# A change to a kernel

A Trainium2 kernel in Tile. Each change is traced through the code before it is run; then its result is given, and at the end why.

## The inputs

From the reference program:

~~~python
D_MODEL = 2048
BATCH = 1
SEQ = 512
DEPTH = 1
Q_BLOCK = 128
HEAD_WIDTH = 128
MLA_HEADS = (D_MODEL // 2) // HEAD_WIDTH
MLA_NOPE_DIM = 128
MLA_ROPE_DIM = 64
MLA_V_DIM = 128
MLA_QK_DIM = MLA_NOPE_DIM + MLA_ROPE_DIM
MLA_Q_RANK = 768
MLA_KV_RANK = 512
MLA_WIDTH = MLA_HEADS * MLA_V_DIM
FOX_HEADS = (D_MODEL // 2) // HEAD_WIDTH
FOX_HEAD_DIM = HEAD_WIDTH
FOX_WIDTH = FOX_HEADS * FOX_HEAD_DIM
D_MIX = MLA_WIDTH + FOX_WIDTH
ROPE_THETA = 10000.0
NORM_EPS = 1e-6
IN_SPLITS = (MLA_Q_RANK, MLA_KV_RANK, MLA_ROPE_DIM, MLA_WIDTH,
             FOX_WIDTH, FOX_WIDTH, FOX_WIDTH, FOX_HEADS, FOX_WIDTH)
D_IN = (MLA_Q_RANK + MLA_KV_RANK + MLA_ROPE_DIM + MLA_WIDTH
        + 4 * FOX_WIDTH + FOX_HEADS)
kernel_name = "hybrid_mla_fox_parallel_heads"
_drawn_inputs = setup_inputs
def setup_inputs(seed: int = 0) -> dict:
    key = jax.random.key(seed)
    ks = jax.random.split(key, 12)
    f32 = jnp.float32
    x = jax.random.normal(ks[0], (BATCH, SEQ, D_MODEL), f32)
    offsets = jax.random.randint(ks[1], (BATCH, 1), 0, 1024, dtype=jnp.int32)
    positions = jnp.arange(SEQ, dtype=jnp.int32)[None, :] + offsets
    g_pre = 1.0 + 0.02 * jax.random.normal(ks[2], (DEPTH, D_MODEL), f32)
    w_in = jax.random.normal(ks[3], (DEPTH, D_MODEL, D_IN), f32) * D_MODEL ** -0.5
    g_q_latent = 1.0 + 0.02 * jax.random.normal(ks[4], (DEPTH, MLA_Q_RANK), f32)
    w_uq = jax.random.normal(ks[5], (DEPTH, MLA_Q_RANK, MLA_HEADS * MLA_QK_DIM), f32) * MLA_Q_RANK ** -0.5
    g_kv_latent = 1.0 + 0.02 * jax.random.normal(ks[6], (DEPTH, MLA_KV_RANK), f32)
    w_ukv = jax.random.normal(ks[7], (DEPTH, MLA_KV_RANK, MLA_HEADS * (MLA_NOPE_DIM + MLA_V_DIM)), f32) * MLA_KV_RANK ** -0.5
    b_forget = 3.0 + 0.1 * jax.random.normal(ks[8], (DEPTH, FOX_HEADS), f32)
    w_out = jax.random.normal(ks[9], (DEPTH, D_MIX, D_MODEL), f32) * D_MIX ** -0.5
    g_post = 1.0 + 0.02 * jax.random.normal(ks[10], (DEPTH, D_MODEL), f32)
    return {"x": x, "positions": positions, "g_pre": g_pre, "w_in": w_in,
            "g_q_latent": g_q_latent, "w_uq": w_uq, "g_kv_latent": g_kv_latent,
            "w_ukv": w_ukv, "b_forget": b_forget, "w_out": w_out, "g_post": g_post}
def setup_inputs(seed=0):
    import zlib
    import numpy as np
    out = dict(_drawn_inputs(seed))
    spreads = {}
    factors = {'g_q_latent': 8.0, 'g_kv_latent': 7.141, 'g_post': 34.294, 'b_forget': 64.0}
    for name, (base, spread) in spreads.items():
        noise = np.random.default_rng([zlib.crc32(name.encode()), seed]).standard_normal(out[name].shape)
        drawn = base * np.exp(spread * noise) if base else spread * noise
        out[name] = __import__('jax').numpy.asarray(drawn.astype(out[name].dtype))
    for name, factor in factors.items():
        out[name] = (out[name] * factor).astype(out[name].dtype)
    return out
~~~

## The kernel

This version passes the check below. Parts that the changes do not touch are left out, as marked.

~~~python
import math
from collections import deque
from contextlib import ExitStack
import numpy as np
import concourse.bass as bass
import concourse.tile as tile
from concourse import mybir
from concourse._compat import with_exitstack
from concourse.masks import make_causal_mask, make_identity
F32 = mybir.dt.float32
F32R = mybir.dt.float32r
I32 = mybir.dt.int32
# ... lines 13 to 15 left out
P = 128
D = 2048
S = 512
NT = S // P
# ... lines 20 to 23 left out
QK = NOPE + ROPE
QR, KVR = 768, 512
EPS = 1e-6
# ... lines 27 to 36 left out
SC_M = QK**-0.5
# ... lines 38 to 44 left out
def split_const(c, bits, n):
    out = []
    for _ in range(n - 1):
# ... lines 48 to 71 left out
):
    nc = tc.nc
    pe, act, dve, pool = nc.tensor, nc.scalar, nc.vector, nc.gpsimd
    cst = ctx.enter_context(tc.tile_pool(name="cst", bufs=1))
    sp = ctx.enter_context(tc.tile_pool(name="sp", bufs=NSLOT))
    wp = ctx.enter_context(tc.tile_pool(name="wp", bufs=3))
# ... lines 78 to 85 left out
    def slot(name, dt=F32, shape=(P, 2, S)):
# ... lines 87 to 91 left out
    def att_bank(name):
        return bank("at", name, 3)
    def tmp(name, n=S):
        return tp.tile([P, n], F32, tag="t", name=name)
    def split(src, name, scale=None, first=0):
        both = slot(name, F32R)
        hi, lo = both[:, 0, :], both[:, 1, :]
        split_into(hi[:, first:], lo[:, first:], src[:, first:], scale)
        return hi, lo
    def whole_block(wholes, i, src, scale=None):
        to = wholes[:, i // 4, i % 4 * P : (i % 4 + 1) * P]
        if scale is None:
            act.copy(to, src[:, :P])
        else:
            act.mul(to, src[:, :P], scale)
        return to
    def in_order(*instructions):
        for i in instructions:
            tc.keep_in_program_order(i)
    def split_into(hi, lo, src, scale=None, pin=False):
        if scale is None:
            a = act.copy(hi, src)
            b = dve.tensor_tensor(out=lo, in0=src, in1=hi.bitcast(F32), op=ALU.subtract)
            if pin:
                in_order(a, b)
        else:
            act.mul(hi, src, scale)
            dve.scalar_tensor_tensor(
                out=lo, in0=src, scalar=scale, in1=hi.bitcast(F32), op0=ALU.mult, op1=ALU.subtract
# ... lines 121 to 125 left out
    def newton_rsqrt(y, v, t):
        dve.tensor_tensor(out=t, in0=y, in1=v, op=ALU.mult)
        dve.tensor_tensor(out=t, in0=t, in1=y, op=ALU.mult)
        dve.tensor_scalar(out=t, in0=t, scalar1=-0.5, scalar2=1.5, op0=ALU.mult, op1=ALU.add)
        dve.tensor_tensor(out=y, in0=y, in1=t, op=ALU.mult)
    warm = cst.tile([P, P], F32, name="warm")
    dve.memset(warm, 0.0)
    wb = att_bank("warm")
# ... lines 134 to 137 left out
    gains = cst.tile([NK, P], F32, name="gains")
# ... lines 139 to 152 left out
    ident = cst.tile([P, P], F32, name="ident")
    make_identity(nc, ident)
    rows_mask = cst.tile([P, S], F32, name="mask")
# ... lines 156 to 158 left out
    ones_r = cst.tile([P, P], F32R, name="ones")
    ones = ones_r.bitcast(F32)
    pool.memset(ones, 1.0)
    small = cst.tile([P, 2], F32, name="small")
    half, dummy = small[:, 0:1], small[:, 1:2]
    chunks = []
    def add_chunks(w, cols, nk, per, width, first_k=0, single=0):
        first = len(chunks)
        k = 0
        while k < nk:
            n = min(1 if k < single else per, nk - k)
            chunks.append((w, cols, first_k + k, n, width))
# ... lines 171 to 177 left out
            return deep[0].tile([P, 1024], F32, tag="raw", name=f"raw{i}", bufs=DEEP)
# ... lines 179 to 181 left out
            return vr.tile([P, 1024], F32, tag="raw", name=f"raw{i}", bufs=2)
        pool = more[0] if more and (i - more[1]) % 6 < 3 else wp
        return pool.tile([P, 1024], F32, tag="raw", name=f"raw{i}", bufs=3)
    def load(i, small=None):
        w, cols, k, n, width = chunks[i]
# ... lines 187 to 205 left out
        v = raw[:, : n * width].rearrange("p (k c) -> p k c", k=n)
        for at, off, cnt in cols:
# ... lines 208 to 217 left out
    def divide(i):
        w, cols, k, n, width = chunks[i]
        m = n * width
        join(i)
        raw = raws.pop(i)
# ... lines 223 to 252 left out
    def add_step(n, mark):
        if n > 0:
            to, _, second = bg[n - 1]
            for a, b in alike(to, second):
                pool.dma_start(a, b, accum_op=ALU.add)
        if 0 <= n < len(bg):
            to, first, _ = bg[n]
# ... lines 260 to 263 left out
    def sum_blocks(g, block, late, width=512, nj=4):
        n = 2 * width
# ... lines 266 to 311 left out
    fox = [{} for _ in range(4)]
# ... lines 313 to 330 left out
    mla = [{} for _ in range(4)]
# ... lines 332 to 379 left out
    gcol = cst.tile([P, NK + 10], F32, name="gcol")
    def make_gcol(rows, lo, n):
        pt = att_bank(f"gt{lo}")
# ... lines 383 to 392 left out
    act.mul(half, ones[:, 0:1], math.pi / 2)
# ... lines 394 to 400 left out
    ssq = cst.tile([P, NT, 8], F32, name="ssq")
    def x_turn(k, meanwhile=None):
        pt = att_bank(f"xt{k}")
# ... lines 404 to 414 left out
    rcol = cst.tile([P, NT], F32, name="rcol")
    rrow = tb.tile([P, S], F32, name="rrow")
    def make_rcol():
        v = cst.tile([P, NT], F32, name="v_pre")
        dve.tensor_reduce(out=v, in_=ssq, op=ALU.add, axis=AX.X)
        dve.tensor_scalar(out=v, in0=v, scalar1=1.0 / D, scalar2=EPS, op0=ALU.mult, op1=ALU.add)
        t = cst.tile([P, NT], F32, name="t_pre")
        act.sqrt(t, v)
        dve.reciprocal(rcol, t)
        newton_rsqrt(rcol, v, t)
    def diagonals(y, name):
        yh, yl = (cst.tile([P, NT], F32R, name=f"{name}{s}") for s in "hl")
        split_into(yh, yl, y)
        dh, dl = (tp.tile([P, S], F32R, tag="t", name=f"{name}d{s}") for s in "hl")
        for i in range(NT):
            c = slice(i * P, (i + 1) * P)
            act.mul(dh[:, c], ident, yh[:, i : i + 1].bitcast(F32))
            dve.tensor_scalar(
                out=dl[:, c], in0=ident, scalar1=yl[:, i : i + 1].bitcast(F32), scalar2=None, op0=ALU.mult
            )
        return dh, dl
    def make_row(out, name, dh, dl):
        pb = att_bank(name)
        pe.matmul(pb, ones_r, dh, start=True, stop=False)
        pe.matmul(pb, ones_r, dl, start=False, stop=True)
        dve.tensor_copy(out, pb)
    todo = deque()
    def pump(n=1):
        for _ in range(n):
# ... lines 444 to 454 left out
            state["tiles"] += 1
            wide = 0 <= state["step"] < len(bg) and bg[state["step"]][0].shape[1] > 1024
            pace = state["pace"] * (1 + wide)
            if state["tiles"] >= pace:
                state["tiles"] -= pace
# ... lines 460 to 472 left out
    def piece_of(banks, t, width):
        if len(banks) == NT:
            return banks[t][:, :width], True
        return banks[t // 2][:, (t % 2) * 256 : (t % 2) * 256 + 256], t % 2 == 0
    def proj_first(rng, banks):
# ... lines 478 to 481 left out
        for i in rng:
            hi, lo = chunk(i, ahead=0)
            n = chunks[i][4]
            for j in range(chunks[i][3]):
                tss = [slice(t * P, (t + 1) * P) for t in range(NT)]
                if k < 4:
                    terms = [(hh, hi), (hl, hi), (hh, lo)]
                    steps = [(m, t) for m in range(3) for t in range(NT)]
                else:
                    terms = [(hh, hi), (hh, lo), (hl, hi)]
                    steps = [(m, t) for t in range(NT) for m in range(3)]
                for at, (m, t) in enumerate(steps):
# ... lines 494 to 508 left out
                for _ in range(3 if k > 2 and k % 2 else 2):
# ... lines 510 to 515 left out
    class Head:
# ... lines 517 to 522 left out
        def scores(self, b):
            n = (b + 1) * P
            nn = n
            s = att_bank(f"s{self.name}{b}")
# ... lines 527 to 530 left out
            else:
                for kind, (qh, ql), (kh, kl) in zip(("nope", "rope"), self.q, self.k):
# ... lines 533 to 542 left out
            dve.tensor_tensor_reduce(
                out=to, in0=src, in1=row, scale=-1.0, scalar=-NEG, op0=ALU.add, op1=ALU.min,
# ... lines 545 to 547 left out
            if self.fox is None:
                unit = nqcol[:, b : b + 1]
                act.mul(st[:, 0:1], st[:, 0:1], qcol[:, b : b + 1])
            act.activation(p, p, AF.Exp, bias=st[:, 0:1], scale=unit, accum_out=st[:, 1:2])
            dve.reciprocal(st[:, 2:3], st[:, 1:2])
            dve.tensor_scalar(out=p, in0=p, scalar1=st[:, 2:3], scalar2=None, op0=ALU.mult)
            self.p[b] = p
        def flip(self, kb):
            n0 = kb * P
            pt = att_bank(f"pt{self.name}{kb}")
# ... lines 558 to 568 left out
        def values(self, kb):
            if kb == 0:
                self.acc = bank("pv", f"pv{self.name}", 1)
            o = self.acc[:, kb * P :]
            if kb == NT - 1:
                pe.matmul(o, self.v[kb], self.pt[kb], start=False, stop=True, skip_group_check=True)
            else:
                mm3(o, *self.v[kb], *self.pt[kb], kb == 0, False, skip_group_check=True)
            self.pt[kb] = None
            if kb == NT - 1:
                self.o = self.gate()
                dve.tensor_tensor(out=self.o, in0=self.acc, in1=self.o, op=ALU.mult)
# ... lines 581 to 585 left out
    def enqueue_values(hs):
        steps = [(h, kb) for h in hs for kb in range(NT)]
        for i in range(len(steps) + 1):
            if i < len(steps):
                h, kb = steps[i]
                todo.append(lambda h=h, kb=kb: h.flip(kb))
            if i > 0:
                h, kb = steps[i - 1]
                todo.append(lambda h=h, kb=kb: h.values(kb))
    def gate_of(o, g, name):
        t = tmp(f"gh{name}")
        dve.scalar_tensor_tensor(out=t, in0=o, scalar=0.5, in1=rrow, op0=ALU.mult, op1=ALU.mult)
        act.activation(g, t, AF.Tanh)
        dve.scalar_tensor_tensor(out=g, in0=g, scalar=1.0, in1=t, op0=ALU.add, op1=ALU.mult)
        return g
    bcol = cst.tile([P, 1], F32, name="bcol")
# ... lines 602 to 607 left out
    def forget_parts(o):
        r = tmp("rft")
        n = ROPE + NH
        for t in range(NT):
            c = slice(t * n, t * n + NH), slice(t * n + NH, (t + 1) * n)
            for a, b in ((c[0].start, L4), (c[0].start + ROPE, KL)):
                m = ROPE if b < KL else NH
                dve.tensor_scalar(
                    out=r[:, a : a + m], in0=o[t][:, b : b + m], scalar1=rcol[:, t : t + 1], scalar2=None,
                    op0=ALU.mult,
                )
        return r
    def forget_sums(r):
# ... lines 621 to 623 left out
        def rows():
            pool.memset(zrow, 0.0)
            pt = att_bank("rf")
# ... lines 627 to 629 left out
        def number(to, src, a, op, b=None, op2=None):
# ... lines 631 to 643 left out
        return [
            rows,
            number(z, rf[R, :], bcol[R, :], ALU.add),
            both(u, z, -1.0, z, ALU.mult, ALU.min),
# ... lines 648 to 652 left out
            lambda: dve.reciprocal(d, d),
            two(ln, ln, d, ALU.mult),
            two(ln, ln, u, ALU.mult),
            number(d, w, 0.0, ALU.is_equal),
            two(d, d, u, ALU.mult),
            two(ln, ln, d, ALU.add),
            both(z, z, 0.0, ln, ALU.min, ALU.subtract),
            number(z, z, -1.0, ALU.mult),
# ... lines 661 to 667 left out
    def forget_keys(both, first):
        full, less = (both[:, i, :].rearrange("p (b c) -> p b c", b=NT) for i in range(2))
        for to, src in ((first, 0), (less[:, 3, :], 1), (less[:, 2, :], 2), (full[:, 3, :], 3)):
            in_order(dve.tensor_tensor(out=to, in0=full[:, src, :], in1=mask, op=ALU.add))
# ... lines 672 to 674 left out
    def rotary_tables():
        ifc = cst.tile([P, 2], F32, name="ifc")
# ... lines 677 to 679 left out
        steps = []
        r = pi.bitcast(F32)
        def names():
# ... lines 683 to 685 left out
            in_order(dve.tensor_copy(n1, pi))
            dve.tensor_scalar(out=r, in0=n1, scalar1=ifc[:, 0:1], scalar2=None, op0=ALU.mult)
        n1 = n2 = None
        steps.append(names)
        def turns(which, c):
            def step():
                n = (n1, n2)[which]
                dve.tensor_scalar(out=n, in0=r, scalar1=1.0 / c, scalar2=RND, op0=ALU.mult, op1=ALU.add)
                dve.tensor_scalar(out=n, in0=n, scalar1=-RND, scalar2=None, op0=ALU.add)
            steps.append(step)
        def take(which, parts):
            for c in parts:
                steps.append(
                    lambda c=c: dve.scalar_tensor_tensor(
                        out=r, in0=(n1, n2)[which], scalar=-c, in1=r, op0=ALU.mult, op1=ALU.add
# ... lines 701 to 710 left out
        def sines():
            lim = 3.1415925
            dve.tensor_scalar(out=r, in0=r, scalar1=lim, scalar2=-lim, op0=ALU.min, op1=ALU.max)
            act.activation(sinT, r, AF.Sin, scale=ifc[:, 1:2])
            dve.scalar_tensor_tensor(out=n1, in0=r, scalar=-1.0, in1=r, op0=ALU.mult, op1=ALU.max)
            act.activation(cosT, n1, AF.Sin, scale=-1.0, bias=half)
        steps.append(sines)
        return steps
    def rotate(src, rows, scale, name):
        a, b = tmp(f"ra{name}"), tmp(f"rb{name}")
        dve.scalar_tensor_tensor(
            out=a[:rows, :], in0=src[:rows, :], scalar=scale, in1=cosT[:rows, :], op0=ALU.mult, op1=ALU.mult
        )
        for r in range(0, rows, 32):
            o = r ^ 32
            dve.scalar_tensor_tensor(
                out=b[o : o + 32, :], in0=src[r : r + 32, :], scalar=scale, in1=sinT[r : r + 32, :],
                op0=ALU.mult, op1=ALU.mult,
# ... lines 729 to 731 left out
    def operand_steps(of, j, pair, names, raw_of, place):
        a = {}
        raw = {}
# ... lines 735 to 747 left out
        steps = []
        for n in names:
            if n == "sums":
                steps += [
# ... lines 752 to 760 left out
            else:
                steps.append(lambda n=n: part(n))
        return steps
# ... lines 764 to 768 left out
    def away_steps(of, j, pair, plain=(), keep=None):
# ... lines 770 to 809 left out
    def along(a, b):
        return [lambda x=x, y=y: (x(), y()) for x, y in zip(a, b)]
# ... lines 812 to 817 left out
    def product(name, g, parts, o, first, last, rate=1, at=None, held=0, side=(), turned=False):
        side = deque(side)
        kk = 0
        def step(j, kk, t, hi, lo):
            if not turned:
                mm3(
                    o[t], *parts(kk, t), hi[:, j, :], lo[:, j, :], first and kk == 0, last and kk == 7,
                    skip_group_check=True,
                )
                return
            for f in range(2):
                c = slice((2 * t + f) * P, (2 * t + f + 1) * P)
                mm3(
                    o[t][:, f * HALF : (f + 1) * HALF], hi[:, j, c], lo[:, j, c], *parts(kk),
                    first and kk == 0 and f == 0, last and kk == 7, skip_group_check=True,
# ... lines 833 to 865 left out
    def fox_q(p):
# ... lines 867 to 870 left out
        for i in range(2):
            t = tmp(f"fqt{p}{i}")
            dve.scalar_tensor_tensor(out=t, in0=qb[i], scalar=SC_F, in1=rrow, op0=ALU.mult, op1=ALU.mult)
# ... lines 874 to 876 left out
    def fox_k(p, wholes):
# ... lines 878 to 880 left out
        for i in range(2):
            t = tmp(f"fkt{p}{i}")
            dve.tensor_tensor(out=t, in0=kb[i], in1=rrow, op=ALU.mult)
# ... lines 884 to 896 left out
    def values_into(tiles, cols, parts, pin=False):
# ... lines 898 to 901 left out
        if pin:
            in_order(last)
    def values_of(name):
        tiles = v_tiles.pop(name)
# ... lines 906 to 931 left out
    hcol, ncol, rneg = (cst.tile([P, NT], F32, name=n) for n in ("hcol", "ncol", "rneg"))
    def scaled(to, o, t0, add, op=ALU.add, col=hcol):
        for t in range(2):
            dve.scalar_tensor_tensor(
                out=to[:, t, :], in0=o[t], scalar=col[:, t0 + t : t0 + t + 1], in1=add[:, t, :], op0=ALU.mult, op1=op
            )
    def scaled_copy(to, o, t0, col=hcol):
# ... lines 939 to 942 left out
    def load_v(pair, both):
        in_order(nc.sync.dma_start(both, v_away[pair].rearrange("p (t c) -> p t c", t=NT)))
        return both
    def split_v(pair, both):
        tiles = v_pair(f"fv{pair}")
# ... lines 948 to 970 left out
    act.mul(hcol, rcol, 0.5)
    act.mul(ncol, rcol, -0.5)
    act.mul(rneg, rcol, -1.0)
# ... lines 974 to 979 left out
    dg = diagonals(rcol, "rrow")
# ... lines 981 to 984 left out
    fox_g(0, [att_bank("fg00"), bank("pv", "fg01", 1)])
# ... lines 986 to 993 left out
    pa, pb = v_block("vpa"), v_block("vpb")
    scaled_copy(pa, A, 0, rcol)
    scaled_copy(pb, A, 2, rcol)
# ... lines 997 to 1003 left out
    scaled_copy(c11, A, 0, rcol)
# ... lines 1005 to 1010 left out
    G = two_of(att_bank, "vg")
    product("g5", "v", operand("g5", "m"), G, True, True)
    c22 = v_block("vc22")
    scaled(c22, G, 2, pb, ALU.subtract, rcol)
# ... lines 1015 to 1020 left out
    scaled(c12, G, 0, pa, ALU.subtract, rcol)
# ... lines 1022 to 1026 left out
    product("q6", "v", operand("q6", "m"), C, True, True)
    scaled(c12, C, 0, c12, col=rcol)
    v_out(c12, 0, 1)
    todo.extend([*f7, *d7[:2]])
    B = two_of(proj_bank, "vp4")
    product("p4", "v", x_block(1, 2), B, True, True)
    drain()
    c21 = v_block("vc21")
    scaled(c21, B, 2, pb, col=rcol)
    product("g7", "v", operand("g7", "m"), C, False, True, side=d7[2:])
    c22, c22_sum = slot("vo22"), c22
    scaled(c22, C, 2, c22_sum, col=rcol)
    v_out(c22, 1, 1)
    c21, c21_sum = slot("vo21"), c21
    scaled(c21, C, 2, c21_sum, col=rneg)
    v_out(c21, 1, 0)
    keys = [load_keys(6 + i, wholes) for i in range(2)]
    seconds.clear()
    v_room.close()
    pp = heads_room.enter_context(tc.tile_pool(name="pp", bufs=2, reuse_waits="tile"))
    set_pace(4.9)
    wait(2)
    heads = None
    for p in range(4):
        if p:
            q, wholes = fox_q(p)
            drain()
            keys = [load_keys(2 * (3 - p) + i, wholes) for i in range(2)]
            vt = load_v(3 - p, v_slot(3 - p))
            enqueue_values(heads)
            todo.insert(10, split_v(3 - p, vt))
            k = fox_k(p, wholes)
            keys = [forget_keys(*a) for a in keys]
            drain()
        else:
            keys = [forget_keys(*a) for a in keys]
            vt = v_slot(3)
            later = split_v(3, vt)
        if p == 2:
            nc.sync.dma_start(gains[0:6, :], g_q.rearrange("o (k p) -> (o k) p", p=P))
            nc.sync.dma_start(gains[6:10, :], g_kv.rearrange("o (k p) -> (o k) p", p=P))
            make_gcol(gains, NK, 10)
        vs = values_of(f"fv{3 - p}")
        heads = []
        for i in range(2):
            h = 2 * (3 - p) + i
            heads.append(
                Head(
                    f"f{h}", [q[i]], [k[i]],
                    vs[i],
                    lambda h=h: gates[h],
                    [tuple(wholes[:, 0, c * P : (c + 1) * P] for c in (i, 2 + i))], keys[i],
                )
            )
        enqueue_scores(heads, 1)
        if p == 0:
            todo.insert(12, lambda vt=vt: load_v(3, vt))
            todo.append(later)
    l4 = slot("l4b", shape=(P, NT, L4))
    nc.sync.dma_start(l4, l4_away.rearrange("p (t c) -> p t c", t=NT))
    todo.append(rotary_key)
    fox_g(3, two_of(proj_bank, "fg3"))
    o_of.extend(gate_slots[p] for p in (3, 2, 1, 0))
    enqueue_values(heads)
    LAT = (("q", (0, 1, 2, 3, 4, 5), QR), ("k", (8, 9, 6, 7), KVR))
    raws_of = [slot("lat4")]
    accs = slot("ls")
    rcol2 = cst.tile([P, NT], F32, name="rcol2")
    dve.tensor_tensor(out=rcol2, in0=rcol, in1=rcol, op=ALU.mult)
    def raw(i):
        return raws_of[(i // 2 + 1) % 5][:, i % 2, :]
    def latent(i, o):
        j = int(i >= 6)
        acc, first = accs[:, j, :], i == LAT[j][1][0]
        dst = acc if first else tmp(f"lq{i}")
        act.square(dst, o)
        if i >= 8:
            act.copy(raw(i), o)
        if not first:
            dve.tensor_tensor(out=acc, in0=acc, in1=dst, op=ALU.add)
# ... lines 1107 to 1132 stand in the diff
    def latent_part(i):
        j = int(i >= 6)
        if j == 0:
            latents[i] = split(raw(i), f"ln{i}", gcol[:, NK + i : NK + i + 1])
            return
        dve.scalar_tensor_tensor(
            out=raw(i), in0=raw(i), scalar=gcol[:, NK + i : NK + i + 1], in1=accs[:, j, :],
            op0=ALU.mult, op1=ALU.mult,
        )
        latents[i] = split(raw(i), f"ln{i}")
    lb = [proj_bank(f"l4{i}") for i in range(2)]
    for i in range(2):
        for t in range(NT):
            pe.transpose(lb[i][:, t * P : (t + 1) * P], l4[:, t, i * P : (i + 1) * P], ident)
        latent(8 + i, lb[i])
    gm = []
    def x_wide(half, tokens):
        ts = slice(tokens * P, tokens * P + HALF)
        return lambda kk: (hh[8 * half + kk][:, ts], hl[8 * half + kk][:, ts])
    def sums_wide(n):
        return lambda kk: [oper[n, "m"][kk // 2][:, x, kk % 2, :] for x in range(2)]
    def lat_block(f, half):
        return [raws_of[1 + 2 * f + t][:, :, half * HALF : (half + 1) * HALF] for t in range(2)]
    def fold(a):
        return a.rearrange("p (f c) -> p f c", f=2)
    def lat_sum(to, o, add, op=ALU.add):
        for t in range(2):
            dve.tensor_tensor(out=to[t], in0=fold(o[t]), in1=add[t], op=op)
    def lat_less(to, o):
        for t in range(2):
            dve.tensor_tensor(out=to[t], in0=to[t], in1=fold(o[t]), op=ALU.subtract)
    def gate(f, top, bottom):
        if f % 2 == 0:
            o_of.append(slot(f"gm{f // 2}"))
        g = o_of[-1][:, f % 2, :]
        pt = att_bank(f"gmt{f}")
        c = slice(f % 4 * P, (f % 4 + 1) * P)
        for t in range(NT):
            pe.transpose(pt[:, t * P : (t + 1) * P], (top, bottom)[t // 2][:, t % 2, c], ident)
        act.activation(g, pt, AF.Tanh)
        dve.scalar_tensor_tensor(out=g, in0=g, scalar=1.0, in1=pt, op0=ALU.add, op1=ALU.mult)
        gm.append(g)
    set_pace(1000)
    A, A2 = ([proj_bank(f"g{n}{t}") for t in range(2)] for n in "lm")
    product("p1", "l", x_wide(0, 0), A, True, True, 2, turned=True)
    drain()
    heads_room.close()
    room = ctx.enter_context(ExitStack())
    deep.extend(
        [
            room.enter_context(tc.tile_pool(name="rw", bufs=DEEP, reuse_waits="tile")),
            state["loaded"], prods["g3", "m"][-1] + 1,
        ]
    )
    seconds.extend([deep[0], EXTRA])
    for j in (1, 0):
        todo.append(
            lambda j=j: todo.extendleft(
                reversed(away_steps("o", j, (o_of[K1[j]], o_of[K2[j]]), ("a11", "a12", "a22")))
            )
        )
    pl = slot("lp")
    for t in range(2):
        act.copy(pl[:, t, :], A[t])
    pl = [fold(pl[:, t, :]) for t in range(2)]
    product("p1", "m", x_block(0, 0), A2, True, True)
    pa, pb = slot("gpa"), slot("gpb")
    scaled_copy(pa, A2, 0)
    scaled_copy(pb, A2, 2)
    f3, f5, f6, f7 = (fetches(n, "m") for n in ("g3", "g5", "q6", "g7"))
    d3, d5, d6, d7 = (divisions(n, "m") for n in ("g3", "g5", "q6", "g7"))
    product("p2", "l", x_wide(1, 0), A, False, True, side=f6, turned=True)
    raws_of += [slot(f"lat{i}") for i in range(2)]
    for t, to in enumerate(lat_block(0, 0)):
        act.copy(to, fold(A[t]))
    B = [att_bank(f"gbl{t}") for t in range(2)]
    product("p4", "l", x_wide(1, 2), B, True, True, turned=True)
    lat_sum(lat_block(0, 1), B, pl)
    product("p2", "m", x_block(1, 0), A2, False, True, side=along(d6, f5))
    c11 = slot("gc11")
    scaled_copy(c11, A2, 0)
    B2 = [proj_bank(f"gbm{t}") for t in range(2)]
    product("p4", "m", x_block(1, 2), B2, True, True, side=f7[:2])
    c21 = slot("gc21")
    scaled(c21, B2, 2, pb)
    drain()
    C, G2 = [att_bank(f"gcl{t}") for t in range(2)], [proj_bank(f"gdm{t}") for t in range(2)]
    product("q6", "l", sums_wide("q6"), C, True, True, side=along(d5, [*f7[2:], *d7[:2]]), turned=True)
    raws_of += [slot(f"lat{i}") for i in (2, 3)]
    lat_sum(lat_block(1, 0), C, pl, ALU.subtract)
    product("g5", "m", operand("g5", "m"), G2, True, True, side=[*d7[2:], *f3[:2]])
    c22 = slot("gc22")
    scaled(c22, G2, 2, pb, ALU.subtract)
    product("g7", "l", sums_wide("g7"), C, False, True, side=[*f3[2:], *d3[:2]], turned=True)
    lat_sum(lat_block(1, 1), C, pl, ALU.subtract)
    lat_less(lat_block(0, 1), C)
    wait(3)
    for i in range(4):
        todo.append(lambda i=i: latent(i, raw(i)))
    G = [proj_bank(f"gdl{t}") for t in range(2)]
    product("g5", "l", sums_wide("g5"), G, True, True, side=d3[2:], turned=True)
    lat_sum(lat_block(1, 1), G, lat_block(1, 1))
    G3 = [att_bank("gel0"), bank("pv", "gel1", 1)]
    product("g3", "l", sums_wide("g3"), G3, True, True, turned=True)
    lat_sum(lat_block(1, 0), G, lat_block(1, 0))
    lat_sum(lat_block(1, 0), G3, lat_block(1, 0))
    wait(2)
# ... lines 1240 to 1247 stand in the diff
    wait(1)
    for i in range(6, 10):
        todo.append(lambda i=i: latent_part(i))
    set_pace(4.5)
    C = [att_bank(f"gcm{t}") for t in range(2)]
    product("q6", "m", operand("q6", "m"), C, True, True, 2)
    c12 = slot("gc12")
    scaled(c12, C, 0, pa, ALU.subtract)
    product("g7", "m", operand("g7", "m"), C, False, True, 2)
    scaled(c21, C, 2, c21, col=ncol)
    scaled(c22, C, 2, c22)
    drain()
    for f in range(4):
        todo.append(lambda f=f: gate(f, c11, c21))
    product("g3", "m", operand("g3", "m"), G2, False, True)
    scaled(c12, G2, 0, c12)
    drain()
    for f in range(4, 8):
        todo.append(lambda f=f: gate(f, c12, c22))
    deep.clear()
    seconds.clear()
    room.close()
    pp = heads_room.enter_context(tc.tile_pool(name="pp", bufs=2, reuse_waits="tile"))
    qnh, qnl = zip(*(latents[i] for i in range(6)))
    knh, knl = zip(*(latents[i] for i in range(6, 10)))
    def sub(to, x, y, op=ALU.subtract):
        for t in range(2):
            dve.tensor_tensor(out=to[:, t, :], in0=x[t], in1=y[t], op=op)
    def halves(a):
        return [a[:, t, :] for t in range(2)]
    todo.extend(operand_steps("u", 0, (raws_of[4], raws_of[0]), ("sums",), tmp, part_slot))
    def latent_x(half, tokens):
        def parts(kk, t):
            ts = slice((tokens + t) * P, (tokens + t + 1) * P)
            return knh[2 * half + kk][:, ts], knl[2 * half + kk][:, ts]
        return parts
    def up_product(name, parts, o, first):
        (i,) = prods[name, "u"]
        hi, lo = chunk(i, ahead_load=6)
        for j in range(2):
            for t in range(2):
                mm3(o[t], *parts(j, t), hi[:, j, :], lo[:, j, :], first and j == 0, j == 1, skip_group_check=True)
            pump(2)
            paced(hi)
    def mla_q(p):
        qb = [proj_bank(f"mq{p}{i}") for i in range(3)]
        proj_T(mla[p]["q"], [(qb[i], P, cols(i * P)) for i in range(3)], qnh, qnl, 2, 6)
        q = [[split(qb[i], f"mq{p}{i}", first=P)] for i in range(2)]
        wholes = slot(f"mw{p}")
        qw = [[whole_block(wholes, i, qb[i])] for i in range(2)]
        a, b = rotate(qb[2], P, 1.0, f"q{p}")
        dve.tensor_tensor(out=a, in0=a, in1=b, op=ALU.add)
        turned = slot(f"rq{p}", F32R)
        for i in range(2):
            r = turned[:, i, :]
            hi, lo = (slice(ROPE * h, ROPE * (h + 1)) for h in (i, 1 - i))
            split_into(r[hi, :], r[lo, :], a[hi, :])
            q[i].append((r, None))
            qw[i].append(r.bitcast(F32))
        return q, qw, wholes
    def mla_k(p, wholes):
        kb = [proj_bank(f"mk{p}{i}") for i in range(2)]
        proj_T(mla[p]["k"], [(kb[i], P, two[i]) for i in range(2)], knh, knl, 2, 6)
        kw = [[whole_block(wholes, 2 + i, kb[i]), krw] for i in range(2)]
        return [[split(kb[i], f"mk{p}{i}"), tuple(keys_turned)] for i in range(2)], kw
    def mla_values(p):
        c = slice(256 * (p % 2), 256 * (p % 2 + 1))
        parts = [up[t // 2, p // 2][:, t % 2, c] for t in range(NT)]
        values_into(v_pair(f"mv{p}"), slice(0, 256), parts)
        for h, v in zip(heads, values_of(f"mv{p}")):
            h.v = v
        enqueue_values(heads)
    up = {}
    for p in range(4):
        if p == 3:
            first = divisions("a11", "o") + [s for j in (2, 3) for s in head_steps(j, ("a11",), tmp, part_slot)]
            for i, s in enumerate(first):
                todo.insert(4 * i + 3, s)
        q, qw, wholes = mla_q(p)
        if p == 0:
# ... lines 1328 to 1345 left out
        heads = [
            Head(
                f"m{2 * p + i}", q[i], k[i], None,
                lambda h=2 * p + i: gm[h],
                list(zip(qw[i], kw[i])),
# ... lines 1351 to 1376 left out
    og = [[None] * 4 for _ in range(NT)]
    sso = cst.tile([P, NT, 4], F32, name="sso")
# ... lines 1379 to 1387 left out
        at = SQ[t][c]
# ... lines 1389 to 1393 left out
    def gain(t, c, o, to=None, place=slot):
        og[t][c] = og_tile(t, c, place) if to is None else to
        dve.tensor_tensor(out=og[t][c], in0=o, in1=gp[c], op=ALU.mult)
    def finish_slowly(t, c, to, y):
        act.mul(to, og[t][c], y)
        pool.dma_start(to, x[piece(t, c)], accum_op=ALU.add)
        nc.sync.dma_start(out[piece(t, c)], to)
    def finish(t, last, o):
        few = cst.tile([P, 5], F32, name=f"fin{t}")
        v, y, w, u, h = (few[:, i : i + 1] for i in range(5))
        dve.tensor_reduce(out=u, in_=sso[:, t, 0:3], op=ALU.add, axis=AX.X)
        dve.tensor_scalar(out=u, in0=u, scalar1=1.0 / D, scalar2=EPS, op0=ALU.mult, op1=ALU.add)
        square(t, last, o)
        dve.tensor_scalar(out=v, in0=sso[:, t, 3:4], scalar1=1.0 / D, scalar2=u, op0=ALU.mult, op1=ALU.add)
        act.sqrt(w, v)
        dve.tensor_scalar(out=h, in0=v, scalar1=-0.5, scalar2=None, op0=ALU.mult)
        og_tile(t, last)
        gain(t, last, o, o)
        dve.reciprocal(y, w)
        dve.tensor_scalar(out=w, in0=y, scalar1=y, scalar2=h, op0=ALU.mult, op1=ALU.mult)
        dve.tensor_scalar(out=y, in0=w, scalar1=1.5, scalar2=y, op0=ALU.add, op1=ALU.mult)
        if t == LAST:
            mix = att_bank("mix")
# ... lines 1417 to 1420 left out
        for i, c in enumerate((0, 1, 3, 2)):
# ... lines 1422 to 1433 left out
            else:
                dve.scalar_tensor_tensor(out=to, in0=og[t][c], scalar=y, in1=xr[t][c], op0=ALU.mult, op1=ALU.add)
            nc.sync.dma_start(out[piece(t, c)], to)
        if t == LAST:
            to, c = rest
            dve.scalar_tensor_tensor(
                out=to[:, PART:], in0=og[t][c][:, PART:], scalar=y, in1=xr[t][c][:, PART:], op0=ALU.mult, op1=ALU.add
            )
            nc.sync.dma_start(out[piece(t, c)][:, PART:], to[:, PART:])
    xr = [[None] * 4 for _ in range(NT)]
# ... lines 1444 to 1482 left out
    B = [att_bank(f"ob0{t}") for t in range(2)]
# ... lines 1484 to 1487 left out
    B2 = [att_bank("ob20"), bank("pv", "ob21", 1)]
# ... lines 1489 to 1511 left out
    G = [att_bank(f"od{t}") for t in range(2)]
    v = three(0, C, G, f)
    C2 = [bank("pv", "oc21", 1), att_bank("oc20")]
# ... lines 1515 to 1520 left out
    end2 = lambda: end(1, v2, G2, att_bank("oh3"))
# ... lines 1522 to 1552 left out
~~~

## The check

Each version is built for the chip and then run in the instruction-level simulator with its race detector on. The run must end, and the outputs must be finite and agree with the reference within bounds. A version can fail by a data race, a semaphore race, a deadlock, NaN or inf, wrong values, a read of memory that it has not written, or a refusal by the build. The simulator fills memory that was never written with NaN and refuses most reads of bytes that still belong to an earlier tile. Tile gives a tile its slot at its first write; tiles of one tag take their slots in the order in which the code first writes them, while other ready work may be reordered; a deadlock over slots is found when the kernel is built.

## Change 1, to the kernel above

~~~diff
--- before.py
+++ after.py
@@ -1107,26 +1107,37 @@
     lat_diag = {}
     qcol, nqcol = (cst.tile([P, NT], F32, name=n) for n in ("qcol", "nqcol"))
     def latent_stats(j):
+        for s in stats_steps(j):
+            s()
+    def stats_steps(j):
         name, _, width = LAT[j]
         acc = accs[:, j, :]
-        pb = att_bank(f"lb{name}")
-        for t in range(NT):
-            pe.matmul(
-                pb[:, t : t + 1], acc[:, t * P : (t + 1) * P], ones[:, 0:1],
-                start=(t == 0), stop=True, skip_group_check=True,
+        v, y, w = (cst.tile([P, NT], F32, name=f"lat{name}_{s}") for s in "vyw")
+        def mean():
+            pb = att_bank(f"lb{name}")
+            for t in range(NT):
+                pe.matmul(
+                    pb[:, t : t + 1], acc[:, t * P : (t + 1) * P], ones[:, 0:1],
+                    start=(t == 0), stop=True, skip_group_check=True,
+                )
+            dve.scalar_tensor_tensor(
+                out=v, in0=pb[:, :NT], scalar=1.0 / width, in1=rcol2, op0=ALU.mult, op1=ALU.mult
             )
-        v, y, w = (cst.tile([P, NT], F32, name=f"lat{name}_{s}") for s in "vyw")
-        dve.scalar_tensor_tensor(out=v, in0=pb[:, :NT], scalar=1.0 / width, in1=rcol2, op0=ALU.mult, op1=ALU.mult)
-        dve.tensor_scalar(out=v, in0=v, scalar1=EPS, scalar2=None, op0=ALU.add)
-        act.sqrt(w, v)
-        dve.reciprocal(y, w)
-        newton_rsqrt(y, v, w)
-        if j == 0:
-            for to, scale in ((qcol, SC_M), (nqcol, -SC_M)):
-                dve.scalar_tensor_tensor(out=to, in0=y, scalar=scale, in1=rcol, op0=ALU.mult, op1=ALU.mult)
-            return
-        dve.tensor_tensor(out=y, in0=y, in1=rcol, op=ALU.mult)
-        lat_diag[j] = diagonals(y, f"lr{name}")
+            dve.tensor_scalar(out=v, in0=v, scalar1=EPS, scalar2=None, op0=ALU.add)
+        def root():
+            act.sqrt(w, v)
+        def steps():
+            dve.reciprocal(y, w)
+            newton_rsqrt(y, v, w)
+            if j == 0:
+                for to, scale in ((qcol, SC_M), (nqcol, -SC_M)):
+                    dve.scalar_tensor_tensor(out=to, in0=y, scalar=scale, in1=rcol, op0=ALU.mult, op1=ALU.mult)
+                return
+            dve.tensor_tensor(out=y, in0=y, in1=rcol, op=ALU.mult)
+        def ends():
+            if j:
+                lat_diag[j] = diagonals(y, f"lr{name}")
+        return [mean, root, steps, ends]
     def latent_row(j):
         make_row(accs[:, j, :], f"lr{LAT[j][0]}", *lat_diag[j])
     latents = {}
@@ -1240,8 +1251,9 @@
     for i in range(4, 8):
         todo.append(lambda i=i: latent(i, raw(i)))
     wait(1)
-    todo.append(lambda: latent_stats(1))
-    for i in range(6):
+    for s, i in zip([*stats_steps(1), None, None], range(6)):
+        if s:
+            todo.append(s)
         todo.append(lambda i=i: latent_part(i))
     todo.append(lambda: latent_row(1))
     todo.append(lambda: latent_stats(0))
~~~

### Trace

**Step 1. The diff, hunk by hunk.**
- Hunk 1 turns `latent_stats(j)` into a loop over `stats_steps(j)`, which returns `[mean, root, steps, ends]`. It touches the cst tiles `v, y, w` named `lat{name}_{s}`, one "at" PSUM bank `lb{name}`, `accs[:, j, :]`, `qcol`/`nqcol`, and the "t" tiles made by `diagonals`.
- Hunk 2 replaces the queue entries `latent_stats(1)`, `latent_part(0..5)` by interleaved ones. `latent_row(1)` and `latent_stats(0)` stay behind them. It touches the entries of `todo` and their order.

**Step 2. The queue by hand.** `[*stats_steps(1), None, None]` has 4 + 2 = 6 entries, and `range(6)` has 6, so `zip` drops no part.
- Trip 0: `mean`, part 0.
- Trip 1: `root`, part 1.
- Trip 2: `steps`, part 2.
- Trip 3: `ends`, part 3.
- Trips 4 and 5: `s` is `None`, so only parts 4 and 5 are queued.

Then come `latent_row(1)`, `latent_stats(0)`, `wait(1)` and parts 6 to 9. Ten entries replace seven. Every latent is still made, since parts 6 to 9 keep their own loop.

**Step 3. Do closures bind the wrong value?** `todo.append(s)` stores the function itself, not a lambda reading `s` later. The part is queued as `lambda i=i: latent_part(i)`, with `i` bound. Inside `stats_steps`, `j`, `acc`, `width`, `v`, `y`, `w` belong to that call. `latent_stats(0)` makes a second call with its own locals. The `s` in `for s in "vyw"` is local to the generator expression. The inner function called `steps` is returned by that name and nothing else in the body uses it. Binding holds.

**Step 4. Names and space in cst.** `stats_steps(1)` runs at queueing time, so `latk_v`, `latk_y`, `latk_w` are named earlier than before. A slot is given at first write, not at the `tile()` call, so the early call costs nothing. Each name is created once per `j`: "k" here, "q" in `latent_stats(0)`. No tile is added in total. `accs[:, j, :]` is only a view, and `accs` is `slot("ls")`, created before this function is defined.

**Step 5. Is each value written before its read?** For j = 1:
- `mean` writes `v` from the bank and `rcol2`, then adds `EPS`.
- `root` reads `v`, writes `w` on ScalarE.
- `steps` reads `w` in `dve.reciprocal(y, w)`, then `newton_rsqrt(y, v, w)` uses `v` and overwrites `w`, then `y` is multiplied by `rcol`.
- `ends` passes `y` to `diagonals`.

That is the old instruction order. The parts placed between write only `latents[i]` and read `raw(i)` and `gcol`; none names `v`, `y`, `w` or `accs[:, 1, :]`, because `if j == 0` returns before the `accs` read. The ScalarE to VectorE crossings are between tile accesses, which receive generated semaphores. There is no raw semaphore in the diff.

**Step 6. Sum of squares.** Does `mean` run before `latent(6)` and `latent(7)` finish `accs[:, 1, :]`? Those are appended by `for i in range(4, 8)` ahead of it, and 8 and 9 were called directly. `mean` is queued last. The next writer of that half is `make_row(accs[:, j, :], ...)` in `latent_row(1)`, which comes after `mean` and carries a write-after-read dependency on its matmuls. The row then feeds parts 6 to 9, still later. Closed.

**Step 7. Early return for j = 0.** The old code returned before the `rcol` multiply and the diagonals. Now `steps` returns after writing `qcol` and `nqcol`, and `ends` is still called. Its `if j:` is false for 0, so `lat_diag[0]` is never made and nothing extra is allocated. For j = 1, `lat_diag[1]` is set in `ends`, three parts before `latent_row(1)` looks it up. No KeyError follows.

**Step 8. PSUM.** Could the split leave an "at" bank open across other allocations? `pb` is local to `mean`, and its only reader, the `scalar_tensor_tensor`, is in `mean` as well. So the bank is written and read within one entry. Even while `gcm0` and `gcm1` hold two of three, one remains for `lbk`, then for `lrk`, then for `lbq`, each freed by its own VectorE read. The four matmuls still use `start=(t == 0)`: the first clears the bits over the bank, and the other three write disjoint columns whose bits are clear, so they overwrite, as the Trainium skill's PSUM page describes. VectorE takes a single PSUM input in that read; `rcol2` is in SBUF.

**Step 9. The "t" tag.** `diagonals` first writes `dh` and `dl`, held until `latent_row(1)`. Formerly six parts lay between; now parts 3, 4 and 5 do. A part below 6 goes through `split`, which takes a `slot`, not a `tmp`. The hold becomes shorter and no new "t" tile enters it. The printed `scaled` calls of the main flow take none either. The body of `pump` is left out; all printed uses treat `todo` as a queue of callables.

**Step 10. The slot tag.** Three more entries may push the later parts past the first write of `gc12`. Can that close a cycle? Each two parts take two slots and release one raw slot (`raws_of[1..3]`), so live count rises with parts done. Delaying parts means `c12` is taken with fewer latents live, and `pa` is released after `scaled(c12, C, 0, pa, ...)`, which reads no part. If the parts come before `c12`, the order is the earlier one. The value of `NSLOT` is left out, but the shift moves demand toward the lighter side. All entries still finish before `qnh, qnl = zip(...)`: `drain()` stands after `product("g7", "m", ...)`, and `latents` 0 to 9 exist there.

**Step 11. Engine neighbours.** ScalarE now has `act.mul` of part 0 before `act.sqrt`, and VectorE has a part's subtract before the reciprocal. These depend on raw latents already written and on `gcol`, made in the `p == 2` trip. Part 0 may wait for a slot, but not for a release that comes from the statistics. `accs` is held slightly longer, yet parts 0 to 5 formerly preceded `latent_row(1)` too, so no new circular wait appears.

**Step 12. Weighing.** Arithmetic and operands are unchanged, and only queue positions move. The riskiest new access is `act.sqrt(w, v)` in an entry apart from its producer, closed by the FIFO order of `mean` before `root` and by the tracked dependency on `v`. The remaining risk is slot order in unseen lines. The forecast is that the version passes.

Verdict before the run: it passes the check (chance of passing: 95 in 100).

### Result

The version passed the check. It also gave the right result on a Trainium2 chip.

## Why change 1 passed

A near version deadlocked:

~~~text
DeadlockException: Deadlock detected!
Tile raw142_5610 (needed by I-5611, InstDMACopy from kernel.py::208) is waiting for a slot of tag 'raw' of pool 'wp' (bufs=3); all of that tag's slots are held by raw136_5290, raw137_5329, raw141_5571.
If the tiles on a line above must be live at the same time, raise bufs= for their tag or give some of them another tag.
  line 1563, in kernel: with _tile.TileContext(nc) as tc:
~~~

From that version to this one:

~~~diff
--- before.py
+++ after.py
@@ -1121,12 +1121,10 @@
                     start=(t == 0), stop=True, skip_group_check=True,
                 )
-            in_order(
-                dve.scalar_tensor_tensor(
-                    out=v, in0=pb[:, :NT], scalar=1.0 / width, in1=rcol2, op0=ALU.mult, op1=ALU.mult
-                ),
-                dve.tensor_scalar(out=v, in0=v, scalar1=EPS, scalar2=None, op0=ALU.add),
+            dve.scalar_tensor_tensor(
+                out=v, in0=pb[:, :NT], scalar=1.0 / width, in1=rcol2, op0=ALU.mult, op1=ALU.mult
             )
+            dve.tensor_scalar(out=v, in0=v, scalar1=EPS, scalar2=None, op0=ALU.add)
         def root():
-            in_order(act.sqrt(w, v))
+            act.sqrt(w, v)
         def steps():
             dve.reciprocal(y, w)
~~~

The change moves the square root and the short VectorE chain in between the latent parts. In dataflow it is safe: `mean` writes `v`, `root` reads it, `steps` reads `w`, and `ends` uses `y`, in queue order.

The place where it could most easily have broken is scheduling. Here `act.sqrt(w, v)` and the two VectorE instructions of `mean` stand without `in_order`, so Tile may let other ready work pass them.

The near version wrapped exactly these three, and `in_order` calls `tc.keep_in_program_order`. The build then stopped: `raw142_5610` found all three slots of tag 'raw' in pool 'wp' held by raw136, raw137 and raw141. No program came out. Among the printed differences only the pins fell away, so leaving these instructions free is what prevents the cycle.

The likely chain is that the pins close a cycle and that instructions that would release raw tiles must stay behind it. The message names the holders, not the pinned instruction, and the body of `load` and most of `divide` are left out.

The rule that tiles of one tag share `bufs` slots and that the builder finds such a deadlock comes from the check's description and the message. That pins caused this one comes from the printed difference.

The trace in hindsight. Steps 5, 6 and 8 decided the data side: written before read, `accs` complete before `mean`, one bank written and read inside `mean`. The recount agrees: 4 + 2 = 6 zipped entries, ten queue entries for seven, parts 3 to 5 between `ends` and `latent_row(1)`.

The gap is coverage. Step 11 looks at engine neighbours, but no step examines tag 'raw' of pool 'wp' or notes that the moved instructions are not pinned, which is where the near version failed. Steps 9 and 10 rested partly on the unseen `pump` and `NSLOT`. The pass settles the slot order that step 12 left open, for this version. The chip run reported separately gave the right result there.

To carry over. When a change interleaves short chains with queued work while weight chunks stream through a three-slot tag, check whether any moved instruction is kept in program order, what it is then kept behind, and what releases of that tag stay behind it.
